# In-place hi/lo splitting of the projection and output weights, with per-half output scales, a new output-tile order and a different choice of score path

A Trainium2 kernel in Tile, reviewed for correctness before it was run.

## The reference

~~~python
import math
import jax, jax.numpy as jnp
from jax import lax
import numpy as np
D_MODEL = 1024
BATCH = 1
SEQ = 2048
DEPTH = 1
HEAD_DIM = 64
MIX_WIDTH = D_MODEL
POOL_WIDTH = MIX_WIDTH // 4
POOL_GROUPS = 4
POOL_GROUP_DIM = POOL_WIDTH // POOL_GROUPS
POOL_WINDOWS = (2, 4, 8, 16)
FOX_WIDTH = MIX_WIDTH // 2
FOX_HEADS = FOX_WIDTH // HEAD_DIM
MEM_HEADS = 4
MEM_WIDTH = MEM_HEADS * HEAD_DIM
N_MEM = 256
Q_BLOCK = 128
EPS = 1e-6
SPLIT_SIZES = (POOL_WIDTH, POOL_WIDTH, FOX_WIDTH, FOX_WIDTH, FOX_WIDTH, FOX_HEADS, FOX_WIDTH, MEM_WIDTH, MEM_WIDTH)
IN_WIDTH = sum(SPLIT_SIZES)
kernel_name = "hymba_pool_fox_memory_layer"
def rms_norm(x, g):
    xf = x.astype(jnp.float32)
    y = xf * lax.rsqrt(jnp.mean(xf * xf, axis=-1, keepdims=True) + EPS)
    return (y * g.astype(jnp.float32)).astype(x.dtype)
def split_cols(proj):
    parts, off = [], 0
    for w in SPLIT_SIZES:
        parts.append(proj[..., off:off + w])
        off += w
    return parts
def to_heads(t, n_heads):
    b, s, _ = t.shape
    return t.reshape(b, s, n_heads, HEAD_DIM).transpose(0, 2, 1, 3)
def from_heads(t):
    b, h, s, d = t.shape
    return t.transpose(0, 2, 1, 3).reshape(b, s, h * d)
def pool_mixer(u, w_pool, scale):
    b, s, _ = u.shape
    uf = u.reshape(b, s, POOL_GROUPS, POOL_GROUP_DIM).astype(jnp.float32)
    csum = jnp.cumsum(uf, axis=1)
    pos = jnp.arange(1, s + 1, dtype=jnp.float32)
    pooled = []
    for g, w in enumerate(POOL_WINDOWS):
        cg = csum[:, :, g]
        lag = jnp.pad(cg, ((0, 0), (w, 0), (0, 0)))[:, :s]
        count = jnp.minimum(pos, float(w))
        pooled.append((cg - lag) / count[None, :, None])
    pooled = jnp.stack(pooled, axis=2)
    d = (pooled - uf).astype(u.dtype)
    y = jnp.einsum('bsgc,gce->bsge', d, w_pool).reshape(b, s, POOL_WIDTH)
    return y * scale
def fox_attention(q, k, v, logf):
    b, h, s, dh = q.shape
    n_blocks = s // Q_BLOCK
    F = jnp.cumsum(logf.astype(jnp.float32), axis=-1)
    qb = q.reshape(b, h, n_blocks, Q_BLOCK, dh).transpose(2, 0, 1, 3, 4)
    Fb = F.reshape(b, h, n_blocks, Q_BLOCK).transpose(2, 0, 1, 3)
    pos_k = jnp.arange(s)
    scale = 1.0 / math.sqrt(dh)
    def block(args):
        qi, Fi, i = args
        logits = jnp.einsum('bhqd,bhkd->bhqk', qi, k).astype(jnp.float32) * scale
        logits = logits + Fi[..., None] - F[:, :, None, :]
        pos_q = i * Q_BLOCK + jnp.arange(Q_BLOCK)
        causal = pos_k[None, :] <= pos_q[:, None]
        logits = jnp.where(causal, logits, -1e30)
        p = jax.nn.softmax(logits, axis=-1)
        return jnp.einsum('bhqk,bhkd->bhqd', p.astype(v.dtype), v)
    out = lax.map(block, (qb, Fb, jnp.arange(n_blocks)))
    return out.transpose(1, 2, 0, 3, 4).reshape(b, h, s, dh)
def memory_attention(q, k, v):
    scale = 1.0 / math.sqrt(q.shape[-1])
    logits = jnp.einsum('bhqd,bhmd->bhqm', q, k).astype(jnp.float32) * scale
    p = jax.nn.softmax(logits, axis=-1)
    return jnp.einsum('bhqm,bhmd->bhqd', p.astype(v.dtype), v)
def setup_inputs(seed: int = 0) -> dict:
    key = jax.random.key(seed)
    ks = jax.random.split(key, 16)
    f32 = jnp.float32
    x = jax.random.normal(ks[0], (BATCH, SEQ, D_MODEL), f32)
    mem = jax.random.normal(ks[1], (BATCH, N_MEM, D_MODEL), f32)
    norm_g = 1.0 + 0.02 * jax.random.normal(ks[2], (DEPTH, D_MODEL), f32)
    w_in = jax.random.normal(ks[3], (DEPTH, D_MODEL, IN_WIDTH), f32) * D_MODEL ** -0.5
    b_f = 1.0 + 4.0 * jax.random.uniform(ks[4], (DEPTH, FOX_HEADS), f32)
    w_pool = jax.random.normal(ks[5], (DEPTH, POOL_GROUPS, POOL_GROUP_DIM, POOL_GROUP_DIM), f32) * POOL_GROUP_DIM ** -0.5
    pool_scale = 1.0 + 0.02 * jax.random.normal(ks[6], (DEPTH, POOL_WIDTH), f32)
    fox_q_g = 1.0 + 0.02 * jax.random.normal(ks[7], (DEPTH, HEAD_DIM), f32)
    fox_k_g = 1.0 + 0.02 * jax.random.normal(ks[8], (DEPTH, HEAD_DIM), f32)
    mem_norm_g = 1.0 + 0.02 * jax.random.normal(ks[9], (DEPTH, D_MODEL), f32)
    w_mem_kv = jax.random.normal(ks[10], (DEPTH, D_MODEL, 2 * MEM_WIDTH), f32) * D_MODEL ** -0.5
    mem_q_g = 1.0 + 0.02 * jax.random.normal(ks[11], (DEPTH, HEAD_DIM), f32)
    mem_k_g = 1.0 + 0.02 * jax.random.normal(ks[12], (DEPTH, HEAD_DIM), f32)
    w_out = jax.random.normal(ks[13], (DEPTH, MIX_WIDTH, D_MODEL), f32) * MIX_WIDTH ** -0.5
    return {"x": x, "mem": mem, "norm_g": norm_g, "w_in": w_in, "b_f": b_f,
            "w_pool": w_pool, "pool_scale": pool_scale, "fox_q_g": fox_q_g,
            "fox_k_g": fox_k_g, "mem_norm_g": mem_norm_g, "w_mem_kv": w_mem_kv,
            "mem_q_g": mem_q_g, "mem_k_g": mem_k_g, "w_out": w_out}
def reference(x, mem, norm_g, w_in, b_f, w_pool, pool_scale, fox_q_g, fox_k_g,
              mem_norm_g, w_mem_kv, mem_q_g, mem_k_g, w_out):
    for l in range(DEPTH):
        h = rms_norm(x, norm_g[l])
        proj = jnp.einsum('bsd,de->bse', h, w_in[l])
        u_a, g_a, q_b, k_b, v_b, f_b, g_b, q_m, g_m = split_cols(proj)
        y_a = pool_mixer(u_a, w_pool[l], pool_scale[l])
        q = rms_norm(to_heads(q_b, FOX_HEADS), fox_q_g[l])
        k = rms_norm(to_heads(k_b, FOX_HEADS), fox_k_g[l])
        v = to_heads(v_b, FOX_HEADS)
        logf = jax.nn.log_sigmoid((f_b + b_f[l]).astype(jnp.float32)).transpose(0, 2, 1)
        y_b = from_heads(fox_attention(q, k, v, logf))
        mem_n = rms_norm(mem, mem_norm_g[l])
        kv = jnp.einsum('bmd,de->bme', mem_n, w_mem_kv[l])
        k_m = rms_norm(to_heads(kv[..., :MEM_WIDTH], MEM_HEADS), mem_k_g[l])
        v_m = to_heads(kv[..., MEM_WIDTH:], MEM_HEADS)
        q_mh = rms_norm(to_heads(q_m, MEM_HEADS), mem_q_g[l])
        y_m = from_heads(memory_attention(q_mh, k_m, v_m))
        mixed = jnp.concatenate([y_a * jax.nn.silu(g_a),
                                 y_b * jax.nn.silu(g_b),
                                 y_m * jax.nn.silu(g_m)], axis=-1)
        x = x + jnp.einsum('bse,ed->bsd', mixed, w_out[l])
    return x
_drawn_inputs = setup_inputs
def setup_inputs(seed=0):
    import zlib
    import numpy as np
    out = dict(_drawn_inputs(seed))
    spreads = {}
    factors = {'norm_g': 6.214,
     'pool_scale': 8.0,
     'fox_q_g': 8.0,
     'fox_k_g': 8.0,
     'mem_norm_g': 8.0,
     'mem_q_g': 8.0,
     'mem_k_g': 8.0}
    for name, (base, spread) in spreads.items():
        noise = np.random.default_rng([zlib.crc32(name.encode()), seed]).standard_normal(out[name].shape)
        drawn = base * np.exp(spread * noise) if base else spread * noise
        out[name] = __import__('jax').numpy.asarray(drawn.astype(out[name].dtype))
    for name, factor in factors.items():
        out[name] = (out[name] * factor).astype(out[name].dtype)
    return out
~~~

## The kernel before

This version passed the check below.

Parts that the change does not touch are left out, as marked.

~~~python
import heapq
import math
from collections import defaultdict
from contextlib import ExitStack
import concourse.bass as bass
import concourse.tile as tile
from concourse import mybir
from concourse._compat import with_exitstack
F32 = mybir.dt.float32
F16 = mybir.dt.float16
BF16 = mybir.dt.bfloat16
AF = mybir.ActivationFunctionType
ALU = mybir.AluOpType
AX = mybir.AxisListType
PSUM = bass.MemoryType.PSUM
DRAM = bass.MemoryType.DRAM
S, D, P = 2048, 1024, 128
KT = D // P
TB = 512
NJ = S // TB
HB = 256
NSW = 4
HD = 64
NM = 256
EPS = 1e-6
WINDOWS = (2, 4, 8, 16)
WA = 512
HK = 1024
WB = 256
NF = 8
LN_P = math.log(256.0)
FAR = 1e30
VW = 132
ONE = 2.0 ** 14
MAX_ROW = 96
COST = {"A": (0.08, 0.00086), "V": (0.07, 0.00105), "G": (0.1, 0.002), "C": (0.07, 0.00053), "S": (0.0, 1.0 / 330e3)}
SEM = 0.2
DGE = (0.45, 0.625)
DGE_GAP = (0.05, 0.67)
DGE_AHEAD = 1.4
DMA_START, DMA_LAT = 0.57, 0.5
MARGIN = 0
PATIENCE = {"A": 6, "V": 6, "S": 3}
BACKLOG = 1.5
class Order:
# ... lines 46 to 74 left out
    def sooner(self, n, *engs):
        return min(engs, key=lambda e: max(self.now, self.free["V" if e == "C" else e]) + COST[e][0] + COST[e][1] * n)
    def calm(self, eng, slack=0.0):
        end = self.now + PATIENCE[eng]
        while self.now < end and self.free[eng] > self.now + slack:
            yield max(self.now + slack - self.free[eng] - 0.01, self.now - end - 0.01)
    def at(self, t):
        if t > self.now:
            yield self.now - t
    def until(self, cond):
        while not cond():
            yield -0.05
# ... lines 87 to 129 left out
    def pair(self, lead, follow, lag):
        a, b = [lead, 0.0, 0.0], [follow, 0.0, 0.0]
        live = [a, b]
        while live or self.heap:
# ... lines 134 to 142 left out
            step = next(e[0], None)
            if step is None:
                live.remove(e)
                continue
            e[2], c = step
            if c < 0:
                e[1] = self.now - c
            else:
                self.pe(c)
def units(gen, start, total, span=1.0):
    done = 0.0
    for c in gen:
        done += max(c, 0.0)
        yield start + span * min(1.0, done / total), c
def chain(*gens):
    for g in gens:
        yield from g
class Layer:
    DEEP = 7
    AHEAD = 1
    BUFS = {
        "x": 3, "st": 4, "w": 2, "b": 2, "pj": 2, "qk": 2, "pv": 2, "p32": 3, "ph": 9, "pt": 6, "qkr": 2, "qsq": 2,
        "gate": 7, "z": 3, "kk": 1, "Q": 2, "cs": 2, "pw": 1, "hy": 3, "mz": 2, "band": 1, "rx": 4, "cs2": 2, "early": 3, "late": 2, "scaled": 1,
    }
    def __init__(self, ctx, tc, a):
        self.tc, self.nc, self.a = tc, tc.nc, a
        self.o = Order(self.BUFS)
        pool = lambda name, bufs, **k: ctx.enter_context(tc.tile_pool(name=name, bufs=bufs, **k))
        self.const = pool("const", 1)
        self.wp = pool("wp", 2)
        self.xp = pool("xp", self.BUFS["x"])
        self.st = pool("st", self.BUFS["st"])
        self.kv = pool("kv", 1)
        self.wk = pool("wk", 2)
# ... lines 177 to 182 left out
    def setup(self):
        nc, a, c = self.nc, self.a, self.const
        self.cols = c.tile([P, 2 * KT + NF], F32, name="cols")
        nc.scalar.dma_start(self.cols, a["norm_gs"])
        self.g_col, self.mg_col = self.cols[:, 0:KT], self.cols[:, KT:2 * KT]
        self.ones32 = c.tile([P, P], F32, name="ones32")
        nc.vector.memset(self.ones32, 1.0)
        self.mhalf = c.tile([P, 2 * 5], F32, name="mhalf")
        nc.vector.memset(self.mhalf, -0.5)
        self.tri = c.tile([P, P], F32, name="tri")
        self.mask = c.tile([P, P], BF16, name="mask")
        self.identb = c.tile([P, P], BF16, name="identb")
        self.identh = c.tile([P, P], F16, name="identh")
        self.bf = self.cols[:, 2 * KT:]
        self.gqk = c.tile([P, 3, HD], F32, name="gqk")
        self.SA, self.SB, self.hA, self.hB, self.eA, self.eB = (
            c.tile([P, NSW + 1], F32, name=n) for n in ("SA", "SB", "hA", "hB", "eA", "eB")
        )
        self.Sz = c.tile([P, NSW], F32, name="Sz_p")
        self.Ug = c.tile([P, KT], F32, name="Ug")
        self.So = c.tile([P, 1], F32, name="So_p")
        self.U = c.tile([P, KT], F32, name="U_p")
        kv = self.kv
        self.K, self.V, self.Q = [], [], []
        for i in range(NJ + 1):
            self.K.append(kv.tile([P, 2, 2, TB], F16, name=f"k{i}"))
        for i in range(NJ + 2):
            self.V.append(kv.tile([P, 4, 2, VW], F16, name=f"v{i}"))
        for i in range(2):
            self.Q.append(kv.tile([P, 2, 3, TB], F16, name=f"q{i}"))
        self.Km = kv.tile([P, 2, 4, NM], F16, name="km")
        self.Vm = kv.tile([P, 2, 4, VW], F16, name="vm")
        self.kk = kv.tile([P, 2, 4, P], F16, name="kk")
        self.qq = kv.tile([P, 3, 4, P], F16, name="qq")
        self.mz = [kv.tile([P, 4, P], F16, name=f"mz{i}") for i in range(2)]
        for m in self.mz:
            nc.gpsimd.memset(m, 0.0)
        self.lnp = c.tile([P, 1], F32, name="lnp")
        nc.vector.memset(self.lnp, LN_P)
        self.fd = self.dr.tile([3 * NF, S], F16, name="fd")
        self.Fc = c.tile([P, NF], F32, name="Fcarry")
# ... lines 224 to 226 left out
        self.xd = [self.dr.tile([P, 2, 2, KT, P], F16, name=f"xd{b}") for b in range(S // HB)]
        self.md = [self.dr.tile([P, NSW, 2, 2, 2, P], F16, name=f"md{b}") for b in range(S // HB)]
# ... lines 229 to 231 left out
    def consts(self):
# ... lines 233 to 235 left out
        sq, gg = (self.pp.tile([P, 4, P], F32, tag="p32", bufs=self.BUFS["p32"], name=f"c{i}") for i in range(2))
# ... lines 237 to 251 left out
        self.done.add("consts")
    def transpose(self, out, src):
        self.nc.sync.dma_start_transpose(
            out.rearrange("p a (t c) -> p (a t) c", c=P), src.rearrange("p a t c -> p (a t c)")
        )
    def copy(self, out, src, n):
        self.nc.sync.dma_start(out, src)
        return self.o.use("S", n)
    def wait(self, key):
        return self.o.until(lambda: key in self.done)
    def prep_x(self, b, mem=False):
# ... lines 263 to 269 left out
        X = box["X"] = self.xp.tile([P, 2, 2, KT, P], F16, tag="x", name=f"x{tag}")
# ... lines 271 to 283 left out
    def prep_rows(self, box, b, t, mem, tag, left):
# ... lines 285 to 289 left out
        xr = self.st.tile([P, D], F32, tag="st", name=f"xr{tag}{t}")
        if not early and not late:
            xs = self.st.tile([P, 2, D], F16, tag="st", name=f"xs{tag}{t}")
# ... lines 293 to 295 left out
        if mem:
            yield from self.wait(("hi", 1, 1))
        elif (b, t) == (1, 1):
            yield from self.wait(("b0", "hi", 5))
        if early:
            et = yield from o.take("early")
            xs = self.early[et[0][1] % len(self.early)]
        if late:
            yield from self.wait("mw used")
            et = yield from o.take("late")
            xs = self.late[et[0][1] % 2]
        rt = yield from o.take("rx")
        ss = self.sm.tile([P, 1], F32, tag="ss_x", bufs=4, name=f"ss{tag}{t}")
        r = self.sm.tile([P, 1], F32, tag="r_x", bufs=4, name=f"r{tag}{t}")
# ... lines 310 to 348 left out
    def load_x(self, p, b):
        o = self.o
        tk = yield from o.take("x")
        X = self.xp.tile([P, 2, 2, KT, P], F16, tag="x", name=f"x{p}_{b}")
# ... lines 353 to 357 left out
    def col_scale(self, acc, n, tag, gs, undo, half=None, eps=None, gk=None):
        nc, o = self.nc, self.o
        ct = yield from o.take("cs")
        s1 = self.sm.tile([P, 1], F32, tag="cs1", name=f"cs1{tag}")
# ... lines 362 to 364 left out
        tp = self.ps_pv.tile([P, TB], F32, tag="pv", name=f"csp{tag}")
        nc.tensor.matmul(tp[:, 0:1], self.ones32, s1, start=True, stop=True)
        yield 0.06
        s2 = self.sm.tile([P, 1], F32, tag="cs2", name=f"cs2{tag}")
        nc.vector.tensor_scalar(s2, tp[:, 0:1], 1e-30, None, op0=ALU.add)
        s3 = self.sm.tile([P, 1], F32, tag="cs3", name=f"cs3{tag}")
# ... lines 371 to 378 left out
        if eps is not None:
            g2 = self.sm.tile([P, 1], F32, tag="wt", name=f"wt{tag}")
# ... lines 381 to 385 left out
        o.give(ct)
    def split_how(self, tag, kt):
        if tag == "a0":
            return (None if kt < 3 else "b0scale", False) if kt not in (1, 3, 5) else (None, True)
        return None, False
    def split_w(self, hi, lo, src, scale, then=None, mid=None, after=None, pooled=False):
        nc, o = self.nc, self.o
        nc.scalar.activation(hi, src, AF.Identity, scale=scale)
        n = src.shape[-1]
        t = o.use("A", 1.2 * n)
        def low():
# ... lines 397 to 399 left out
            if after:
                yield from self.wait(after)
            if pooled:
                nc.gpsimd.tensor_tensor(src, src, scale.broadcast_to([P, n]), op=ALU.mult)
# ... lines 404 to 413 left out
    def prep_cols(self, src, n, gcol, tag, undo, half, eps, out, key=None, extra=None, keep=None, pace=1.0):
# ... lines 415 to 419 left out
        acc = self.sm.tile([P, KT], F32, tag="wacc", name=f"wacc{tag}")
        box = {}
        def fetch(i, phase):
            if keep is not None:
                w, tk = keep[i], []
            else:
                tk = yield from o.take("st")
                w = self.st.tile([P, per, 1024 // per], F32, tag="st", name=f"w{phase}{tag}{i}")
# ... lines 428 to 453 left out
        gs = self.sm.tile([P, 1], F32, tag="wgs", name=f"wgs{tag}")
# ... lines 455 to 457 left out
        gk = self.sm.tile([P, KT], F32, tag="wgk", name=f"wgk{tag}")
# ... lines 459 to 462 left out
        if key:
            self.W[key] = (hi, lo)
        for i in range(ni):
            if i + 1 < ni:
                o.spawn(fetch(i + 1, 1))
            yield from arrive(1, i)
            w, tk = box.pop((1, i))
            for k in range(per):
                kt = i * per + k
                def then(kt=kt, i=i, tk=tk):
                    left.remove(kt)
                    self.done.add((tag, kt))
                    if not any(x // per == i for x in left):
                        o.give(tk)
                yield from o.calm("A")
                mid = lambda kt=kt: self.done.add((tag, "hi", kt))
                self.split_w(hi[kt][:, :n], lo[kt][:, :n], w[:, k, :n], gk[:, kt:kt + 1], then, mid, *self.split_how(tag, kt))
                yield -max(pace, 0.3)
        yield from o.until(lambda: not left)
        o.give(wt)
    def w_tiles(self, tag, names, ncol, slot, key):
        def gen():
            self.W[("ticket",) + key] = yield from self.o.take(slot)
            ts = [self.wp.tile([P, KT, ncol], F16, tag=n, name=f"{n}{tag}") for n in names]
            self.W[("tiles",) + key] = ts
            return tuple([t[:, k] for k in range(KT)] for t in ts)
        return gen
    def prep_a(self, p, pace=1.0):
        keep = None
        if p == 0:
            keep = [k.rearrange("p a b c -> p (a b c)").bitcast(F32).rearrange("p (k c) -> p k c", c=WA) for k in self.K[1:5]]
        c = slice(p, p + 1)
        yield from self.prep_cols(
            self.a["w_a"][p], WA, self.g_col, f"a{p}", self.SA[:, c], self.hA[:, c], self.eA[:, c],
            self.w_tiles(p, ("ah", "al"), WA, "w", ("a", p)), key=("a", p), keep=keep, pace=pace,
        )
        self.done.add(("a", p))
    def prep_b(self, p, pace=1.0):
        nc, a, o = self.nc, self.a, self.o
        c = slice(p, p + 1)
        n = 192 + (NF if p == 0 else 0)
        keep = None
        if p == 0:
            keep = [
                q.rearrange("p a b c -> p (a b c)").bitcast(F32)[:, :4 * n].rearrange("p (k c) -> p k c", c=n) for q in self.Q
            ]
        yield from self.prep_cols(
            a["w_b"][p], n, self.g_col, f"b{p}", self.SB[:, c], self.hB[:, c], self.eB[:, c],
            self.w_tiles(p, ("bh", "bl"), WB + NF, "b", ("b", p)), key=("b", p), extra=a["w_f"] if p == 0 else None, keep=keep,
            pace=pace,
        )
        self.done.add(("b", p))
    def prep_z(self, p):
        nc, a, o = self.nc, self.a, self.o
        c = slice(p, p + 1)
        if p > 0:
            yield from o.until(lambda: ("b", p) in self.W)
        pt = yield from o.take("pw")
        pw = self.sm.tile([HD, 2, HD], F32, tag="pw", bufs=1, name=f"pw{p}")
        nc.sync.dma_start(pw[:, 0, :], a["w_pool"][p])
        nc.sync.dma_start(pw[:, 1, :], a["pool_scale"][p:p + 1, :].partition_broadcast(HD).squeeze(1))
        st = yield from o.take("st")
        ut = self.st.tile([P, D], F32, tag="st", name=f"ut{p}")
        nc.sync.dma_start(ut[0:HD], a["w_uT"][p])
        yield from o.at(o.use("S", 1 << 18))
        nc.vector.tensor_tensor(pw[:, 0, :], pw[:, 0, :], pw[:, 1, :], op=ALU.mult)
        yield from o.at(o.use("V", HD))
        tk = yield from o.take("pv")
        zp = self.ps_pv.tile([P, TB], F32, tag="pv", name=f"zp{p}")
        for kt in range(KT):
            nc.tensor.matmul(
                zp[:, kt * HD:(kt + 1) * HD], ut[0:HD, kt * P:(kt + 1) * P], pw[:, 0, :], start=True, stop=True
            )
        yield 0.9
        o.give(st)
        o.give(pt)
        if p == 0:
            wk = yield from o.take("p32")
            wz = self.pp.tile([P, KT, HD], F32, tag="p32", bufs=self.BUFS["p32"], name=f"wz{p}")
        else:
            wk = yield from o.take("st")
            wz = self.st.tile([P, KT, HD], F32, tag="st", name=f"wz{p}")
        nc.vector.tensor_tensor(
            wz, zp.rearrange("p (k c) -> p k c", c=HD), self.g_col.unsqueeze(2).broadcast_to([P, KT, HD]), op=ALU.mult
        )
        acc = self.sm.tile([P, 1], F32, tag="zacc", name=f"zacc{p}")
        nc.vector.tensor_reduce(acc, wz, axis=AX.XY, op=ALU.max, apply_absolute_value=True)
        yield from o.at(o.use("V", 2 * TB))
        o.give(tk)
        gz = self.sm.tile([P, 1], F32, tag="wgz", name=f"wgz{p}")
        yield from self.col_scale(acc, 1, f"z{p}", gz, self.Sz[:, c])
        yield from o.until(lambda: ("b", p) in self.W)
        hi, lo = self.W[("tiles", "b", p)]
        nx = 192 + (NF if p == 0 else 0)
        hi, lo = hi[:, :, nx:nx + HD], lo[:, :, nx:nx + HD]
        nc.scalar.activation(hi, wz, AF.Identity, scale=gz)
        yield from o.at(o.use("A", 1.1 * TB))
        nc.vector.scalar_tensor_tensor(lo, wz, gz, hi, op0=ALU.mult, op1=ALU.subtract)
        yield from o.at(o.use("V", TB + 60))
        o.give(wk)
        self.done.add(("z", p))
        bt = yield from o.take("band")
        bd = self.sm.tile([P, 4, P], F16, tag="band", bufs=1, name=f"band{p}")
# ... lines 566 to 568 left out
    def prep_wout(self):
        nc, a, o = self.nc, self.a, self.o
        u = self.U
        lo, hi = slice(0, 64), slice(64, 128)
        for p in range(NSW):
            c = slice(p, p + 1)
            c0, c1 = slice(2 * p, 2 * p + 1), slice(2 * p + 1, 2 * p + 2)
            mul = lambda out, x, f, y: nc.vector.scalar_tensor_tensor(out, x, f, y, op0=ALU.mult, op1=ALU.mult)
            mul(u[:, c0], self.SA[:, c], 2.0 ** 41, self.SA[:, c])
            mul(u[lo, c1], self.SB[lo, c], 2.0 ** 42, self.Sz[lo, c])
            mul(u[hi, c1], self.SB[hi, c], 2.0 ** 41, self.SA[hi, NSW:NSW + 1])
            o.use("V", 1, 0.2)
        wt = yield from o.take("cs2")
        acc = self.sm.tile([P, KT], F32, tag="wacc", name="oacc")
        for kt in range(KT):
            st = yield from o.take("st")
            w = self.st.tile([P, D], F32, tag="st", name=f"oq{kt}")
            yield from o.calm("S", BACKLOG)
            yield from o.at(self.copy(w, a["w_o"][kt * P:(kt + 1) * P, :], 1 << 19))
            nc.vector.tensor_reduce(acc[:, kt:kt + 1], w, axis=AX.X, op=ALU.max, apply_absolute_value=True)
            yield from o.at(o.use("V", D))
            o.give(st)
            yield -2.0
        nc.vector.tensor_tensor(acc, acc, u, op=ALU.mult)
        o.use("V", KT)
        gs = self.sm.tile([P, 1], F32, tag="wgs", name="ogs")
        yield from self.col_scale(acc, KT, "o", gs, self.So, gk=(u, self.Ug))
        nc.vector.tensor_scalar(self.So, self.So, 256.0, None, op0=ALU.mult)
        yield from o.at(o.use("V", 1, 0.2))
        o.give(wt)
    def split_wout(self, half, pace=1.0):
        nc, a, o = self.nc, self.a, self.o
        box = {}
        def fetch(k2):
            st = yield from o.take("st")
            w = self.st.tile([P, 2, WA], F32, tag="st", name=f"ow{half}{k2}")
            rows = a["w_o"][2 * k2 * P:(2 * k2 + 2) * P, half * WA:(half + 1) * WA]
            yield from o.calm("S", BACKLOG)
            yield from o.at(self.copy(w, rows.rearrange("(k p) c -> p k c", p=P), 1 << 19))
            box[k2] = (w, st)
        for k2 in range(KT // 2):
            o.spawn(fetch(k2))
        hi, lo = yield from self.w_tiles(f"o{half}", ("ah", "al"), WA, "w", ("o", half))()
        self.W[("o", half)] = (hi, lo)
        for kt in range(KT):
            yield from o.until(lambda: kt // 2 in box)
            w, st = box[kt // 2]
            def then(kt=kt, st=st):
                self.done.add((f"o{half}", kt))
                if (f"o{half}", kt ^ 1) in self.done:
                    o.give(st)
            self.split_w(hi[kt], lo[kt], w[:, kt % 2, :], self.Ug[:, kt:kt + 1], then)
            yield -pace
    def mm3(self, out, X, t, hi, lo, ncol, tag=None, key=None):
        nc = self.nc
        if key:
            yield from self.wait(key)
        for kt in range(KT):
            if tag:
                yield from self.wait((tag, kt))
            for i, (l, r) in enumerate(((0, hi), (0, lo), (1, hi))):
                rows = X[:, t, l, kt, :] if len(X.shape) == 5 else X[:, kt // 2, t, l, kt % 2, :]
                nc.tensor.matmul(
                    out, rows, r[kt][:, :ncol], start=(kt == 0 and i == 0), stop=(kt == KT - 1 and i == 2)
                )
            if kt % 2:
                yield 6 * (ncol / 2400.0 + 0.004)
    def mm_first(self, outs, X, hi):
        nc = self.nc
        late = 2
        for kt in range(KT + late):
            for t, k in ((0, kt), (1, kt - late)):
                if 0 <= k < KT:
                    if t == 0:
                        yield from self.wait(("a0", "hi", k))
                    elif k == 0:
                        yield from self.wait(("x", 0, 1))
                    for l in range(2):
                        nc.tensor.matmul(outs[t], X[:, t, l, k, :], hi[k], start=(k == 0 and l == 0), stop=False)
                    yield 2 * (WA / 2400.0 + 0.004)
    def mm_last(self, out, X, t, lo):
        for k in range(KT):
            yield from self.wait(("a0", k))
            self.nc.tensor.matmul(out, X[:, t, 0, k, :], lo[k], start=False, stop=(k == KT - 1))
            if k % 2:
                yield 2 * (WA / 2400.0 + 0.004)
    def mem_weights(self):
        c = slice(NSW, NSW + 1)
        raw = [t.rearrange("p (i k) c -> p i k c", i=2) for t in self.raw_m]
        keep = [r[:, i] for r in raw for i in range(2)]
        def tiles():
            yield from self.wait(("a", 0))
            ks = [k.rearrange("p a b c -> p (a b) c") for k in self.K[1:5]]
            return [ks[k // 4][:, k % 4] for k in range(KT)], [ks[2 + k // 4][:, k % 4] for k in range(KT)]
        yield from self.prep_cols(
            self.a["w_mkv"], WA, self.mg_col, "m", self.SA[:, c], self.hA[:, c], self.eA[:, c], tiles, key="m", keep=keep, pace=0.5
        )
        self.o.give(self.raw_t)
# ... lines 667 to 673 left out
    def mem_heads(self):
        nc, o = self.nc, self.o
        c = slice(NSW, NSW + 1)
        yield from self.wait("mw")
        yield from o.until(lambda: "mem" in self.X)
        X, xt = self.X.pop("mem")
        hi, lo = self.W["m"]
        rt = yield from o.take("p32", 2)
        kr, sq = (self.pp.tile([P, 2, 4, HD], F32, tag="p32", bufs=self.BUFS["p32"], name=f"kmr{i}") for i in range(2))
# ... lines 683 to 699 left out
        for t in range(2):
            tk = yield from o.take("pj")
            pj = self.ps_pj.tile([P, TB], F32, tag="pj", name=f"mpj{t}")
# ... lines 703 to 706 left out
        def rest():
            yield from o.until(lambda: not left)
            ss = self.sm.tile([P, 2, 4], F32, tag="ssm", name="ssm")
# ... lines 710 to 712 left out
            rr = self.sm.tile([P, 2, 4], F32, tag="rrm", name="rrm")
# ... lines 714 to 721 left out
            kk = self.pp.tile([P, 4, 2, P], F16, tag="ph", bufs=self.BUFS["ph"], name="kkm")
# ... lines 723 to 740 left out
    def proj(self, p, j):
        nc, o = self.nc, self.o
        n = p * NJ + j
        V = self.V[n % (NJ + 2)]
        zt = yield from o.take("z")
        z = self.wk.tile([P, 2, 4, HD], F16, tag="z", bufs=self.BUFS["z"], name=f"z{p}{j}")
        nb = WB + (NF if p == 0 else 0)
        fz = None
        if p == 0:
            fz = self.sm.tile([P, 4, NF], F32, tag="fz", name=f"fz{j}")
# ... lines 751 to 754 left out
        for half in range(2):
# ... lines 756 to 760 left out
            raw = self.wk.tile([P, 2, 5, HD], F32, tag="qkr", name=f"raw{tag}")
            ss = self.sm.tile([P, 2, 5], F32, tag="ss", name=f"ss{tag}")
            gate = self.wk.tile([P, 2, 4 * HD], F32, tag="gate", bufs=self.BUFS["gate"], name=f"gate{tag}")
# ... lines 764 to 768 left out
            if n == 0 and half == 0:
                first = []
                for u in range(2):
                    tk = yield from o.take("pj")
                    first.append((self.ps_pj.tile([P, TB], F32, tag="pj", name=f"pa{p}{j}{u}"), tk))
                yield from self.wait(("x", 0, 0))
                yield from self.mm_first([f[0] for f in first], X, hi)
            for u in range(2):
# ... lines 777 to 780 left out
                else:
                    tk = yield from o.take("pj")
                    pj = self.ps_pj.tile([P, TB], F32, tag="pj", name=f"pa{p}{j}{t}")
# ... lines 784 to 787 left out
                sqs.append(self.wk.tile([P, 5, HD], F32, tag="qsq", name=f"sq{tag}{u}"))
                o.spawn(self.evac_a(p, t, pj, tk, raw[:, u], sqs[u], V, gate[:, u], lambda u=u, left=left: left.remove((0, u))), SEM)
            yield from self.wait(("b", p))
            yield from self.wait(("z", p))
            hi, lo = self.W[("b", p)]
            for u in range(2):
                t = 2 * half + u
                tk = yield from o.take("pj")
                pj = self.ps_pj.tile([P, TB], F32, tag="pj", name=f"pb{p}{j}{t}")
# ... lines 797 to 808 left out
    def free_x(self, p, b, xt):
        o = self.o
        if p == 0:
            yield from self.wait(("xd", b))
        o.give(xt)
        nxt = p * 2 * NJ + b + 3
        if 2 * NJ <= nxt < NSW * 2 * NJ:
            yield from self.load_x(*divmod(nxt, 2 * NJ))
    def evac_a(self, p, t, pj, tk, raw, sq, V, gate, fin):
        nc, o = self.nc, self.o
        q = pj[:, 0:256].rearrange("p (h d) -> p h d", d=HD)
# ... lines 820 to 834 left out
        fin()
    def evac_b(self, p, t, pj, nb, tk, raw, sq, gate, z, fz, fin):
        nc, o = self.nc, self.o
        nc.scalar.activation(gate[:, 128:256], pj[:, 0:128], AF.Tanh, scale=self.hB[:, p:p + 1])
# ... lines 839 to 859 left out
    def qk_norm(self, n, half, raw, ss, sqs, left, tickets, normed):
        nc, o = self.nc, self.o
        p, j = divmod(n, NJ)
        yield from self.wait("consts")
        yield from o.until(lambda: not left)
        for u in range(2):
# ... lines 866 to 872 left out
        rr = self.sm.tile([P, 2, 5], F32, tag="rr", name=f"rr{n}{half}")
# ... lines 874 to 906 left out
    def transpose_in(self, n, gates, normed):
        nc, o = self.nc, self.o
        p, j = divmod(n, NJ)
        if p == 0:
            yield from self.wait(("forget", j))
        yield from o.until(lambda: 0 in normed and 1 in normed)
        if n > 0:
            yield from self.wait("mem")
        else:
            yield from self.wait(("x", 1, 0))
            yield from self.wait(("x", 1, 1))
            yield from self.wait(("x", "mem", 0))
            yield from self.wait(("x", "mem", 1))
        qt = yield from o.take("Q")
        if n >= NJ + 1:
            yield from o.until(lambda: self.scored >= (n - NJ - 1) // NJ * NJ + NJ)
        Q, K = self.Q[n % 2], self.K[n % (NJ + 1)]
# ... lines 924 to 948 left out
    def forget(self, j, fz, left):
        nc, o = self.nc, self.o
        yield from o.until(lambda: not any(i for i, _ in left))
        az = self.sm.tile([P, 4, NF], F32, tag="faz", name=f"faz{j}")
        lf = self.sm.tile([P, 4, NF], F32, tag="flf", name=f"flf{j}")
# ... lines 954 to 963 left out
        fp = self.ps_pv.tile([P, 5, NF], F32, tag="pv", name=f"fp{j}")
# ... lines 965 to 971 left out
        F = self.sm.tile([P, 4, NF], F32, tag="fF", name=f"fF{j}")
        pc = self.sm.tile([P, 4, NF, 3], F16, tag="fpc", name=f"fpc{j}")
# ... lines 974 to 982 left out
        ft = self.ps_pv.tile([3 * NF, TB], F32, tag="pv", name=f"ft{j}")
# ... lines 984 to 988 left out
        fs = self.sm.tile([3 * NF, TB], F16, tag="fs", bufs=1, name=f"fs{j}")
# ... lines 990 to 1003 left out
    def cut(self, piece):
        parts, room = [], 0
        for i, k0, w, off in piece:
            for b in range(0, w, TB):
                bw = min(TB, w - b)
                if bw > room:
                    parts.append([])
                    room = TB
                parts[-1].append((i, k0 + b, bw, off + b))
                room -= bw
        return parts
    def turned(self, j, h):
        return h == 2 or j < 2
    def columns(self, j, h):
        if h == 2:
            return [[[(0, 0, TB)], [(1, 0, TB)]]]
# ... lines 1020 to 1022 left out
    def turned_scores(self, n, h, piece, qk):
# ... lines 1024 to 1026 left out
        Q1, Q2 = self.Q[n % 2][:r, 0, h], self.Q[n % 2][:, 1, h]
        kw = dict(skip_group_check=True)
        cost = 0.0
        for b, bank in enumerate(piece):
            at = b * TB
            for i, (kb, q0, w) in enumerate(bank):
                ks = slice(kb % 4 * P, kb % 4 * P + P)
                if h < 2:
                    K = self.K[(p * NJ + kb // 4) % (NJ + 1)]
# ... lines 1036 to 1047 left out
    def peak(self, n, h, c, piece, qk, tk, head):
# ... lines 1049 to 1073 left out
        mp = self.ps_pv.tile([P, TB], F32, tag="pv", name=f"mp{n}{h}")
# ... lines 1075 to 1084 left out
    def spread(self, n, h, c, piece, qk, tk, head):
# ... lines 1086 to 1088 left out
        for b, ((k, sub), place) in enumerate(zip(subs, places)):
            w = sum(x[2] for x in sub)
            ht = yield from o.claim(place[1])
            hl = self.pp.tile([P, 2 * TB], F16, tag="ph", bufs=self.BUFS["ph"], name=f"ph{n}{h}{k}")
            pt = yield from o.claim(place[0])
            p32 = self.pp.tile([P, TB], F32, tag="p32", bufs=self.BUFS["p32"], name=f"p{n}{h}{k}")
# ... lines 1095 to 1099 left out
        o.give(tk)
    def scores(self, n, h, piece, qk, peak=False):
        nc = self.nc
        p, j = divmod(n, NJ)
# ... lines 1104 to 1130 left out
    def soften(self, job):
# ... lines 1132 to 1151 left out
        for sub, place in zip(subs, places):
            ht = yield from o.claim(place[1])
            hl = self.pp.tile([P, 2 * TB], F16, tag="ph", bufs=self.BUFS["ph"], name=f"ph{n}{h}{sub[0]}")
            pt = yield from o.claim(place[0])
            p32 = self.pp.tile([P, TB], F32, tag="p32", bufs=self.BUFS["p32"], name=f"p{n}{h}{sub[0]}")
# ... lines 1157 to 1165 left out
        if g and i1 == 4:
            al = head["al"] = self.sm.tile([P, 4], F32, tag="al", bufs=3, name=f"al{n}{h}")
# ... lines 1168 to 1172 left out
    def halves(self, n, h, c, w, p32, pt, hl, ht, place, head):
# ... lines 1174 to 1183 left out
        T = self.pp.tile([P, 8, P], F16, tag="pt", bufs=self.BUFS["pt"], name=f"pt{n}{h}{c}")
# ... lines 1185 to 1189 left out
    def weigh(self, job):
# ... lines 1191 to 1196 left out
        if g not in head["pv"]:
            tk = yield from o.take("pv")
            head["pv"][g] = (self.ps_pv.tile([P, 4, HD + 1], F32, tag="pv", name=f"pv{n}{h}{g}"), tk)
# ... lines 1200 to 1222 left out
    def part(self, n, h, head):
# ... lines 1224 to 1226 left out
        y = self.sm.tile([P, 4, HD + 1], F32, tag="hy", bufs=self.BUFS["hy"], name=f"hy{n}{h}")
# ... lines 1228 to 1232 left out
    def finish(self, n, h, head):
# ... lines 1234 to 1237 left out
        rs = self.sm.tile([P, 4], F32, tag="rs", name=f"rs{n}{h}")
# ... lines 1239 to 1245 left out
        else:
            yt = yield from o.take("hy")
            y = self.sm.tile([P, 4, HD + 1], F32, tag="hy", bufs=self.BUFS["hy"], name=f"hy{n}{h}")
# ... lines 1249 to 1265 left out
    def attention(self):
# ... lines 1267 to 1294 left out
        def open_head(head):
            n, h = head["n"], head["h"]
            head["mn"] = self.sm.tile([P, 2, 4], F32, tag="mn", bufs=4, name=f"mn{n}{h}")
            if not head["turned"]:
                head["nm"] = self.sm.tile([P, 2, 4], F32, tag="nm", bufs=4, name=f"nm{n}{h}")
# ... lines 1300 to 1304 left out
        while todo:
# ... lines 1306 to 1326 left out
            qk = self.ps_qk.tile([P, 1024], F32, tag="qk", name=f"q{n}{h}{len(step['todo'])}_{len(step['rest'])}")
# ... lines 1328 to 1365 left out
    def store_mixed(self, n, gates):
        nc, o = self.nc, self.o
        p, j = divmod(n, NJ)
        for h in range(3):
            yield from self.wait(("y", n, h))
        for u, (g, gt) in enumerate(gates):
            places = [o.reserve(tag) for tag in ("ph", "pt")]
            mt = yield from o.claim(places[0])
            m = self.pp.tile([P, 2, 2, 4 * HD], F16, tag="ph", bufs=self.BUFS["ph"], name=f"mh{n}{u}")
# ... lines 1375 to 1380 left out
            T = self.pp.tile([P, 2, 2, 2, P], F16, tag="pt", bufs=self.BUFS["pt"], name=f"mt{n}{u}")
# ... lines 1382 to 1388 left out
    def pool_mix(self, p, j, gates):
# ... lines 1390 to 1395 left out
        y = self.ps_pv.tile([P, 4, HD], F32, tag="pv", name=f"y{p}{j}")
# ... lines 1397 to 1425 left out
    def load_mixed(self, b):
        o = self.o
        yield from self.wait(("mixed", (NSW - 1) * NJ + b // 2))
        xt = yield from o.take("x")
        X = self.xp.tile([P, NSW, 2, 2, 2, P], F16, tag="x", name=f"om{b}")
        yield from o.at(self.copy(X, self.md[b], 1 << 20))
        self.X[("o", b)] = (X, xt)
    def residual(self, b, half, box):
        o = self.o
        st = yield from o.take("st")
        xr = self.st.tile([P, 2, WA], F32, tag="st", name=f"xo{b}{half}")
        src = self.a["x"][b * HB:(b + 1) * HB, half * WA:(half + 1) * WA]
        yield from o.at(self.copy(xr, src.rearrange("(t p) c -> p t c", p=P), 1 << 19))
        box["x"] = (xr, st)
    def outproj(self, b, half, ahead):
        nc, a, o = self.nc, self.a, self.o
        boxes = self.boxes
        for i in ahead:
            boxes[i] = {}
            o.spawn(chain(self.wait(("o1" if i[1] else "o0", KT - 1)), self.residual(*i, boxes[i])))
        yield from o.until(lambda: ("o", b) in self.X)
        X, xt = self.X[("o", b)]
        cs = slice(half * WA, (half + 1) * WA)
        yield from o.until(lambda: ("o", half) in self.W)
        hi, lo = self.W[("o", half)]
        box = boxes[(b, half)]
        def evac(t, pj, tk):
            yield from o.until(lambda: "x" in box)
            xr, st = box["x"]
            nc.vector.scalar_tensor_tensor(xr[:, t, :], pj, self.So, xr[:, t, :], op0=ALU.mult, op1=ALU.add)
            yield from o.at(o.use("V", WA))
            o.give(tk)
            row = b * HB + t * P
            yield from o.at(self.copy(a["out"][row:row + P, cs], xr[:, t, :], 1 << 18))
            if t == 1:
                o.give(st)
        for t in range(2):
            tk = yield from o.take("pj")
            pj = self.ps_pj.tile([P, TB], F32, tag="pj", name=f"po{b}{half}{t}")
            yield from self.mm3(pj, X, t, hi, lo, WA, f"o{half}" if (f"o{half}", KT - 1) not in self.done else None)
            o.spawn(evac(t, pj, tk), SEM)
        if half:
# ... lines 1468 to 1470 left out
    def lead(self):
        n_steps = NSW * NJ
        o = self.o
        for n in range(n_steps):
            p, j = divmod(n, NJ)
            if p < NSW - 1:
                if j == 1:
                    o.spawn(chain(self.prep_b(p + 1, 1.5), self.prep_a(p + 1, 1.0 if p == 0 else 3.0)))
# ... lines 1479 to 1484 left out
            yield from units(self.proj(p, j), n, 30.8)
            if n == 0:
                yield from units(self.mem_heads(), 1, 10.3, 0.01)
        order = [(0, 0), (1, 0), (0, 1), (1, 1)] + [(b, half) for b in range(2, 2 * NJ) for half in range(2)]
        for i, (b, half) in enumerate(order):
            ahead = order[:3] if i == 0 else order[i + 2:i + 3]
            yield from units(self.outproj(b, half, ahead), n_steps + 0.325 * i, 10.25, 0.325)
    def warm_up(self):
        nc, o = self.nc, self.o
        yield from self.wait(("hi", 0, 0))
        w = self.early[0][:, 0, :TB]
        tk = yield from o.take("pj")
        pj = self.ps_pj.tile([P, TB], F32, tag="pj", name="warm_pj")
        for i in range(13):
            nc.tensor.matmul(pj, w[:, :P], w, start=True, stop=True)
        yield 3.0
        o.give(tk)
    def build(self):
        o = self.o
        with self.tc.manual_schedule():
            self.setup()
            self.raw_t = o.first("w")
            bt = o.first("b")
            self.late = [k.rearrange("p a b c -> p (a b c)").rearrange("p (i c) -> p i c", i=2) for k in self.K[NJ - 1:]]
            self.early = [self.K[0].rearrange("p a b c -> p (a b c)").rearrange("p (i c) -> p i c", i=2)]
            for n in ("bh", "bl"):
                t = self.wp.tile([P, KT, WB + NF], F16, tag=n, name=f"raw{n}")
                self.early.append(t.rearrange("p a b -> p (a b)")[:, :2 * D].rearrange("p (i c) -> p i c", i=2))
            self.raw_m = [self.wp.tile([P, 4, WA], F32, tag=n, name=f"raw{n}") for n in ("ah", "al")]
            o.spawn(self.warm_up())
            o.spawn(self.prep_x(0))
            o.spawn(self.prep_a(0, 0.0), 0.1)
            o.spawn(self.consts(), 0.2)
            o.spawn(chain(self.wait(("xt", 0, 1)), self.prep_b(0, 0.0)))
            o.spawn(chain(self.wait(("xt", 0, 1)), self.prep_x(1)))
            o.spawn(self.prep_z(0), 0.3)
            o.spawn(self.mem_weights(), 26.0)
            o.spawn(self.prep_x(0, mem=True), 15.0)
            o.spawn(self.prep_x(2), 25.0)
            o.spawn(chain(self.wait(("x", "mem", 0)), self.wait(("x", "mem", 1)), o.done(lambda: o.give(bt))))
            o.pair(self.lead(), self.follow(), 1.1)
@with_exitstack
# ... lines 1527 to 1564 left out
def kernel(**inputs):
# ... lines 1566 to 1569 left out
    a = {
        n: nc.dram_tensor(f"in_{n}", v.shape, mybir.dt.from_np(v.dtype), kind="ExternalInput").ap() for n, v in arrays.items()
    }
    a["out"] = nc.dram_tensor("out_0_dram", (S, D), F32, kind="ExternalOutput").ap()
# ... lines 1574 to 1578 left out
~~~

## The change

Weights for passes 1 to 3 and for the output projection are loaded as fp32 straight into the tile that will hold their fp16 hi/lo parts. The raw rows sit one row ahead, so splitting row `kt` overwrites only raw row `kt - 1`, which has already been consumed. This removes the staging tiles and the second read of each weight from DRAM, and each half of the output weight gets its own scale. Output blocks run three deep on the first half while the second half's weights arrive, one `ph` buffer pays part of the SBUF cost, and only the memory head keeps the transposed score path.

~~~diff
--- before.py
+++ after.py
@@ -160,9 +160,9 @@
 class Layer:
     DEEP = 7
     AHEAD = 1
     BUFS = {
-        "x": 3, "st": 4, "w": 2, "b": 2, "pj": 2, "qk": 2, "pv": 2, "p32": 3, "ph": 9, "pt": 6, "qkr": 2, "qsq": 2,
+        "x": 3, "st": 4, "w": 2, "b": 2, "pj": 2, "qk": 2, "pv": 2, "p32": 3, "ph": 8, "pt": 6, "qkr": 2, "qsq": 2,
         "gate": 7, "z": 3, "kk": 1, "Q": 2, "cs": 2, "pw": 1, "hy": 3, "mz": 2, "band": 1, "rx": 4, "cs2": 2, "early": 3, "late": 2, "scaled": 1,
     }
     def __init__(self, ctx, tc, a):
         self.tc, self.nc, self.a = tc, tc.nc, a
@@ -198,10 +198,10 @@
         self.SA, self.SB, self.hA, self.hB, self.eA, self.eB = (
             c.tile([P, NSW + 1], F32, name=n) for n in ("SA", "SB", "hA", "hB", "eA", "eB")
         )
         self.Sz = c.tile([P, NSW], F32, name="Sz_p")
-        self.Ug = c.tile([P, KT], F32, name="Ug")
-        self.So = c.tile([P, 1], F32, name="So_p")
+        self.Ug = c.tile([P, 2, KT], F32, name="Ug")
+        self.So = c.tile([P, 2], F32, name="So_p")
         self.U = c.tile([P, KT], F32, name="U_p")
         kv = self.kv
         self.K, self.V, self.Q = [], [], []
         for i in range(NJ + 1):
@@ -479,24 +479,72 @@
                 self.split_w(hi[kt][:, :n], lo[kt][:, :n], w[:, k, :n], gk[:, kt:kt + 1], then, mid, *self.split_how(tag, kt))
                 yield -max(pace, 0.3)
         yield from o.until(lambda: not left)
         o.give(wt)
-    def w_tiles(self, tag, names, ncol, slot, key):
+    def w_tiles(self, tag, name, ncol, slot, key):
         def gen():
             self.W[("ticket",) + key] = yield from self.o.take(slot)
-            ts = [self.wp.tile([P, KT, ncol], F16, tag=n, name=f"{n}{tag}") for n in names]
-            self.W[("tiles",) + key] = ts
-            return tuple([t[:, k] for k in range(KT)] for t in ts)
+            t = self.wp.tile([P, KT + 1, 2, ncol], F16, tag=name, name=f"{name}{tag}")
+            self.W[("tiles",) + key] = [t[:, 0:KT, i] for i in range(2)]
+            self.W[("raw",) + key] = self.raw_rows(t)
+            return tuple([t[:, k, i] for k in range(KT)] for i in range(2))
         return gen
+    def raw_rows(self, t):
+        return t[:, 1:KT + 1].rearrange("p k i c -> p k (i c)").bitcast(F32)
+    def split_own(self, src, n, gcol, tag, undo, half, eps, out, key, pace, after=None, gk=None):
+        nc, o = self.nc, self.o
+        per = 4 if n <= 256 else 2
+        ni = KT // per
+        hi, lo = yield from out()
+        raw = self.W[("raw",) + key]
+        if after:
+            yield from self.wait(after)
+        wt = yield from o.take("cs2")
+        acc = self.sm.tile([P, KT], F32, tag="wacc", name=f"wacc{tag}")
+        here = set()
+        def fetch():
+            for i in range(ni):
+                ks = slice(i * per, (i + 1) * per)
+                yield from o.calm("S", BACKLOG)
+                t = self.copy(
+                    raw[:, ks, :n], src[i * per * P:(i + 1) * per * P, :].rearrange("(k p) c -> p k c", p=P), per * n * 512
+                )
+                o.spawn(o.done(lambda i=i: here.add(i)), t - o.now)
+        o.spawn(fetch())
+        for i in range(ni):
+            yield from o.until(lambda: i in here)
+            yield from o.calm("V")
+            ks = slice(i * per, (i + 1) * per)
+            nc.vector.tensor_reduce(acc[:, ks], raw[:, ks, :n], axis=AX.X, op=ALU.max, apply_absolute_value=True)
+            o.use("V", per * n)
+            yield -pace
+        gs = self.sm.tile([P, 1], F32, tag="wgs", name=f"wgs{tag}")
+        if gk is None:
+            gk = self.sm.tile([P, KT], F32, tag="wgk", name=f"wgk{tag}")
+        nc.vector.tensor_tensor(acc, acc, gcol, op=ALU.mult)
+        o.use("V", KT)
+        yield from self.col_scale(acc, KT, tag, gs, undo, half, eps, (gcol, gk))
+        self.W[key] = (hi, lo)
+        for kt in range(KT):
+            if kt:
+                yield from self.wait((tag, kt - 1))
+            yield from o.calm("A")
+            then = lambda kt=kt: self.done.add((tag, kt))
+            self.split_w(hi[kt][:, :n], lo[kt][:, :n], raw[:, kt, :n], gk[:, kt:kt + 1], then)
+            yield -max(pace, 0.3)
+        yield from self.wait((tag, KT - 1))
+        o.give(wt)
     def prep_a(self, p, pace=1.0):
         keep = None
         if p == 0:
             keep = [k.rearrange("p a b c -> p (a b c)").bitcast(F32).rearrange("p (k c) -> p k c", c=WA) for k in self.K[1:5]]
         c = slice(p, p + 1)
-        yield from self.prep_cols(
-            self.a["w_a"][p], WA, self.g_col, f"a{p}", self.SA[:, c], self.hA[:, c], self.eA[:, c],
-            self.w_tiles(p, ("ah", "al"), WA, "w", ("a", p)), key=("a", p), keep=keep, pace=pace,
-        )
+        out = self.w_tiles(p, "wa", WA, "w", ("a", p))
+        args = (self.a["w_a"][p], WA, self.g_col, f"a{p}", self.SA[:, c], self.hA[:, c], self.eA[:, c], out)
+        if p == 0:
+            yield from self.prep_cols(*args, key=("a", p), keep=keep, pace=pace)
+        else:
+            yield from self.split_own(*args, ("a", p), pace)
         self.done.add(("a", p))
     def prep_b(self, p, pace=1.0):
         nc, a, o = self.nc, self.a, self.o
         c = slice(p, p + 1)
@@ -505,13 +553,14 @@
         if p == 0:
             keep = [
                 q.rearrange("p a b c -> p (a b c)").bitcast(F32)[:, :4 * n].rearrange("p (k c) -> p k c", c=n) for q in self.Q
             ]
-        yield from self.prep_cols(
-            a["w_b"][p], n, self.g_col, f"b{p}", self.SB[:, c], self.hB[:, c], self.eB[:, c],
-            self.w_tiles(p, ("bh", "bl"), WB + NF, "b", ("b", p)), key=("b", p), extra=a["w_f"] if p == 0 else None, keep=keep,
-            pace=pace,
-        )
+        out = self.w_tiles(p, "wb", WB + NF, "b", ("b", p))
+        args = (a["w_b"][p], n, self.g_col, f"b{p}", self.SB[:, c], self.hB[:, c], self.eB[:, c], out)
+        if p == 0:
+            yield from self.prep_cols(*args, key=("b", p), extra=a["w_f"], keep=keep, pace=pace)
+        else:
+            yield from self.split_own(*args, ("b", p), pace)
         self.done.add(("b", p))
     def prep_z(self, p):
         nc, a, o = self.nc, self.a, self.o
         c = slice(p, p + 1)
@@ -550,9 +599,9 @@
         yield from o.at(o.use("V", 2 * TB))
         o.give(tk)
         gz = self.sm.tile([P, 1], F32, tag="wgz", name=f"wgz{p}")
         yield from self.col_scale(acc, 1, f"z{p}", gz, self.Sz[:, c])
-        yield from o.until(lambda: ("b", p) in self.W)
+        yield from o.until(lambda: ("b", p) in (self.done if p else self.W))
         hi, lo = self.W[("tiles", "b", p)]
         nx = 192 + (NF if p == 0 else 0)
         hi, lo = hi[:, :, nx:nx + HD], lo[:, :, nx:nx + HD]
         nc.scalar.activation(hi, wz, AF.Identity, scale=gz)
@@ -573,53 +622,19 @@
         for p in range(NSW):
             c = slice(p, p + 1)
             c0, c1 = slice(2 * p, 2 * p + 1), slice(2 * p + 1, 2 * p + 2)
             mul = lambda out, x, f, y: nc.vector.scalar_tensor_tensor(out, x, f, y, op0=ALU.mult, op1=ALU.mult)
-            mul(u[:, c0], self.SA[:, c], 2.0 ** 41, self.SA[:, c])
-            mul(u[lo, c1], self.SB[lo, c], 2.0 ** 42, self.Sz[lo, c])
-            mul(u[hi, c1], self.SB[hi, c], 2.0 ** 41, self.SA[hi, NSW:NSW + 1])
-            o.use("V", 1, 0.2)
-        wt = yield from o.take("cs2")
-        acc = self.sm.tile([P, KT], F32, tag="wacc", name="oacc")
-        for kt in range(KT):
-            st = yield from o.take("st")
-            w = self.st.tile([P, D], F32, tag="st", name=f"oq{kt}")
-            yield from o.calm("S", BACKLOG)
-            yield from o.at(self.copy(w, a["w_o"][kt * P:(kt + 1) * P, :], 1 << 19))
-            nc.vector.tensor_reduce(acc[:, kt:kt + 1], w, axis=AX.X, op=ALU.max, apply_absolute_value=True)
-            yield from o.at(o.use("V", D))
-            o.give(st)
-            yield -2.0
-        nc.vector.tensor_tensor(acc, acc, u, op=ALU.mult)
-        o.use("V", KT)
-        gs = self.sm.tile([P, 1], F32, tag="wgs", name="ogs")
-        yield from self.col_scale(acc, KT, "o", gs, self.So, gk=(u, self.Ug))
-        nc.vector.tensor_scalar(self.So, self.So, 256.0, None, op0=ALU.mult)
-        yield from o.at(o.use("V", 1, 0.2))
-        o.give(wt)
+            mul(u[:, c0], self.SA[:, c], 2.0 ** 49, self.SA[:, c])
+            mul(u[lo, c1], self.SB[lo, c], 2.0 ** 50, self.Sz[lo, c])
+            mul(u[hi, c1], self.SB[hi, c], 2.0 ** 49, self.SA[hi, NSW:NSW + 1])
+            yield from o.at(o.use("V", 1, 0.2))
+        self.done.add("U")
     def split_wout(self, half, pace=1.0):
         nc, a, o = self.nc, self.a, self.o
-        box = {}
-        def fetch(k2):
-            st = yield from o.take("st")
-            w = self.st.tile([P, 2, WA], F32, tag="st", name=f"ow{half}{k2}")
-            rows = a["w_o"][2 * k2 * P:(2 * k2 + 2) * P, half * WA:(half + 1) * WA]
-            yield from o.calm("S", BACKLOG)
-            yield from o.at(self.copy(w, rows.rearrange("(k p) c -> p k c", p=P), 1 << 19))
-            box[k2] = (w, st)
-        for k2 in range(KT // 2):
-            o.spawn(fetch(k2))
-        hi, lo = yield from self.w_tiles(f"o{half}", ("ah", "al"), WA, "w", ("o", half))()
-        self.W[("o", half)] = (hi, lo)
-        for kt in range(KT):
-            yield from o.until(lambda: kt // 2 in box)
-            w, st = box[kt // 2]
-            def then(kt=kt, st=st):
-                self.done.add((f"o{half}", kt))
-                if (f"o{half}", kt ^ 1) in self.done:
-                    o.give(st)
-            self.split_w(hi[kt], lo[kt], w[:, kt % 2, :], self.Ug[:, kt:kt + 1], then)
-            yield -pace
+        yield from self.split_own(
+            a["w_o"][:, half * WA:(half + 1) * WA], WA, self.U, f"o{half}", self.So[:, half:half + 1], None, None,
+            self.w_tiles(f"o{half}", "wa", WA, "w", ("o", half)), ("o", half), pace, "U", self.Ug[:, half],
+        )
     def mm3(self, out, X, t, hi, lo, ncol, tag=None, key=None):
         nc = self.nc
         if key:
             yield from self.wait(key)
@@ -653,10 +668,9 @@
             if k % 2:
                 yield 2 * (WA / 2400.0 + 0.004)
     def mem_weights(self):
         c = slice(NSW, NSW + 1)
-        raw = [t.rearrange("p (i k) c -> p i k c", i=2) for t in self.raw_m]
-        keep = [r[:, i] for r in raw for i in range(2)]
+        keep = [self.raw_m[:, 2 * i:2 * i + 2] for i in range(4)]
         def tiles():
             yield from self.wait(("a", 0))
             ks = [k.rearrange("p a b c -> p (a b) c") for k in self.K[1:5]]
             return [ks[k // 4][:, k % 4] for k in range(KT)], [ks[2 + k // 4][:, k % 4] for k in range(KT)]
@@ -1012,9 +1026,9 @@
                 parts[-1].append((i, k0 + b, bw, off + b))
                 room -= bw
         return parts
     def turned(self, j, h):
-        return h == 2 or j < 2
+        return h==2
     def columns(self, j, h):
         if h == 2:
             return [[[(0, 0, TB)], [(1, 0, TB)]]]
         k = 4 * j
@@ -1451,9 +1465,9 @@
         box = boxes[(b, half)]
         def evac(t, pj, tk):
             yield from o.until(lambda: "x" in box)
             xr, st = box["x"]
-            nc.vector.scalar_tensor_tensor(xr[:, t, :], pj, self.So, xr[:, t, :], op0=ALU.mult, op1=ALU.add)
+            nc.vector.scalar_tensor_tensor(xr[:, t, :], pj, self.So[:, half:half + 1], xr[:, t, :], op0=ALU.mult, op1=ALU.add)
             yield from o.at(o.use("V", WA))
             o.give(tk)
             row = b * HB + t * P
             yield from o.at(self.copy(a["out"][row:row + P, cs], xr[:, t, :], 1 << 18))
@@ -1484,9 +1498,9 @@
                     o.spawn(self.load_mixed(b))
             yield from units(self.proj(p, j), n, 30.8)
             if n == 0:
                 yield from units(self.mem_heads(), 1, 10.3, 0.01)
-        order = [(0, 0), (1, 0), (0, 1), (1, 1)] + [(b, half) for b in range(2, 2 * NJ) for half in range(2)]
+        order = [(b, half) for half in range(2) for b in range(3)] + [(b, half) for b in range(3, 2 * NJ) for half in range(2)]
         for i, (b, half) in enumerate(order):
             ahead = order[:3] if i == 0 else order[i + 2:i + 3]
             yield from units(self.outproj(b, half, ahead), n_steps + 0.325 * i, 10.25, 0.325)
     def warm_up(self):
@@ -1506,12 +1520,11 @@
             self.raw_t = o.first("w")
             bt = o.first("b")
             self.late = [k.rearrange("p a b c -> p (a b c)").rearrange("p (i c) -> p i c", i=2) for k in self.K[NJ - 1:]]
             self.early = [self.K[0].rearrange("p a b c -> p (a b c)").rearrange("p (i c) -> p i c", i=2)]
-            for n in ("bh", "bl"):
-                t = self.wp.tile([P, KT, WB + NF], F16, tag=n, name=f"raw{n}")
-                self.early.append(t.rearrange("p a b -> p (a b)")[:, :2 * D].rearrange("p (i c) -> p i c", i=2))
-            self.raw_m = [self.wp.tile([P, 4, WA], F32, tag=n, name=f"raw{n}") for n in ("ah", "al")]
+            t = self.wp.tile([P, KT + 1, 2, WB + NF], F16, tag="wb", name="rawb").rearrange("p k i c -> p (k i c)")
+            self.early += [t[:, i * 2 * D:(i + 1) * 2 * D].rearrange("p (i c) -> p i c", i=2) for i in range(2)]
+            self.raw_m = self.raw_rows(self.wp.tile([P, KT + 1, 2, WA], F16, tag="wa", name="rawa"))
             o.spawn(self.warm_up())
             o.spawn(self.prep_x(0))
             o.spawn(self.prep_a(0, 0.0), 0.1)
             o.spawn(self.consts(), 0.2)
~~~

## The check

The check is the build for the chip, then a run in the instruction-level simulator with its race detector on. The run must end, and the outputs must be finite and agree with the reference within bounds. The ways it can end:

A. it passes
B. a data race: two accesses to the same memory (SBUF, PSUM or DRAM) that nothing orders, a PSUM bank conflict among them
C. a semaphore race: a wait that different increments can meet, or an increment or clear that is not ordered with a wait and can change what the wait sees
D. deadlock or hang: instructions wait on each other for ever, whether the build finds the cycle, the simulator stops, or the run times out
E. NaN or inf turns up in an output or on the way
F. wrong values: finite, but they differ from the reference by more than the check allows
G. a read of memory that was never written or still holds another tile's data, or an access out of bounds
H. the build refuses the kernel: no space, an operand or instruction that the hardware rules do not allow, or a check of the builder such as low-precision accumulation
I. the chip stops the program with an error

## The review, before the run

**In-place split (highest risk by design).** The tile is `[P, KT + 1, 2, ncol]` F16, and `raw_rows` views rows 1..8 as F32.
- Splitting `kt` reads tile row `kt+1` and writes hi and lo into row `kt`, so no instruction overlaps its own input.
- Row `kt` held raw `kt-1`. Its last reader is the low part of `kt-1`, which is emitted before `yield from self.wait((tag, kt - 1))` returns, and Tile then orders the overwrite.
- The first hi write needs `gk`, which needs every `tensor_reduce`, so all loads have landed.
- F32 offsets are whole: row 1 starts at F16 element 1024 or 528, both even.

**Pool columns of `wb` for p > 0.** Raw row bytes 0..768 overlap hi columns 192..255 (bytes 384..512). An early z write would destroy unread raw data. The wait now uses `self.done if p else self.W`, so z writes only after all eight rows are split. For p = 0 the raw data is in `Q`, so the old condition still suffices. Columns 0..191 plus 192..255 cover the 256 read by `mm3`; for p = 0, 200 + 64 = 264.

**Start-up overlays.** The two `early` views need 2 × 2048 = 4096 of the 4752 F16 elements in `rawb`. `raw_m[:, 2*i:2*i+2]` gives four `[P, 2, 512]` F32 pieces, as before.

**Tickets.** `split_own` takes `w` or `b` first and `cs2` afterwards. `prep_z` holds `st` while waiting for `("b", p)`, but `split_own` uses no `st`, so no cycle forms. `o1` waits for the slot of `a3`, freed by the last projection, which does not depend on it. `wacc` and `wgs` are bounded by two `cs2` tickets, as before.

**Output order.** (0,0), (1,0), (2,0) precede (0,1), so three X tiles are live before one is returned; `x` has three buffers. This needs the unshown lines to load blocks 0, 1 and 2 up front, which `free_x`'s distance of 3 suggests. `ahead` still covers every entry: indices 0–2 at i = 0, then i + 2. At most a few residuals hold `st`.

**Scales.** The factor 256 moves from `So` into U (2^41→2^49, 2^42→2^50). `gs` falls by 2^8, so `Ug` is unchanged, and the undo factor rises by 2^8. `evac` uses the matching `So[:, half:half + 1]`.

**SBUF space.** `wa` grows from 32768 to 36864 B and `wb` from 16896 to 19008 B, while `ph` gives back 2048 B, for a net of about +4.2 KB. Adding up the visible tiles gives roughly 223 KB before and 227.5 KB after, against 229376 B per partition (the Trainium skill's SBUF page). The old total already exceeds 208 KiB, so this kernel evidently does not reserve the full DMA scratch. It fits, with less than 2 KB left. Keeping nine `ph` buffers would just overflow, which explains the reduction.

**Score path (least trusted).** `return h==2` sends fox heads of j = 0 and 1 through the row-wise path, which previously ran only for j ≥ 2, always with two key groups. Now a row fits in 1024 columns and there is a single group.
- `finish` has an `else` branch that allocates its own `hy`, and `al` is made only when `g` is nonzero, so a single group appears to be supported.
- Turned heads evidently need row maxima, and `scores` takes `peak=False`, so the same row layouts were probably already exercised for j < 2.
- `nm` has four buffers. With two jobs per head at j = 0 and only two `qk` tiles in PSUM, about three heads are live.

Much of this path is not shown, so some doubt stays.

**Safe.** PSUM banks are unchanged: pj 2, qk 4, pv 2. No explicit semaphores are touched. `w_tiles` has no visible caller with the old signature.

Chances: A 66%, B 1%, C 1%, D 9%, E 2%, F 6%, G 4%, H 10%, I 1%.

Forecast: A.

## The result

The version passed the check. It also gave the right result on a Trainium2 chip.

## Which parts matter

Each of these was run through the same check:

- the change without its part at lines 164 to 203 (from `"x": 3, "st": 4, "w": 2, "b": 2, "pj": 2, "qk": 2, "pv": 2, "p32": 3, `) of the kernel before: was refused by the build ("AssertionError: tensor_scalar free size mismatch: AP[0] has 1 elements per partition, AP[1] has 8 elements per partition /   line 159, in chain: yield from g /   line 633, in split_wout: yield from self.split_own(")

## Why

The version passed the check and gave the right result on a Trainium2 chip. The risky places hold for these reasons.

**In-place split.** The tile is `[P, KT + 1, 2, ncol]`, and `raw_rows` starts the F32 view at row 1.
- Raw block `kt` lies in row `kt + 1`, while its hi and lo parts go to row `kt`. No split writes the row that holds its own raw block.
- Row `kt` held raw block `kt - 1`, which is also read by the deferred low part of `kt - 1`. `yield from self.wait((tag, kt - 1))` keeps the hi write of `kt` behind that read in the order of emission, and Tile then adds the dependency.
- If the hi write of `kt` were emitted first, the low part would read fp16 bytes as fp32 over part of the row and give a wrong result, possibly not finite (not run).
- No hi write can come before the reductions. Its scale `gk` comes from `acc`, which collects the maxima of all eight raw blocks.

**Pool columns in `wb`.** For p > 0, `prep_z` writes columns 192 to 255 of all eight rows.
- In the hi part that is bytes 384 to 512 of each row, inside the 768 raw bytes that rows 1 to 7 hold. In the lo part it is bytes 912 to 1040, outside them.
- `self.W[key]` is set before the split loop, so the old condition could have let the hi write destroy raw data.
- `("b", p) in (self.done if p else self.W)` waits until `prep_b` has finished. For p = 0 the raw data lies in `Q`, so the looser condition is enough. The old wait under the new layout was not run.

**Scales per half.** `split_wout` passes `self.Ug[:, half]`, which must hold eight values for each half.
- The run with the old `BUFS`, `Ug` and `So` lines decides this. The build refused it with "tensor_scalar free size mismatch: AP[0] has 1 elements per partition, AP[1] has 8 elements per partition", inside `split_own` called from `split_wout`.
- On the old `[P, KT]` tile that index names one column, against the eight values of `U`.
- The removed multiplication of `So` by 256 reappears as 2^41 to 2^49 and 2^42 to 2^50 in `U`. `evac` reads `self.So[:, half:half + 1]`, so each half uses its own factor.

**Output order.** The order is now (0,0), (1,0), (2,0), (0,1), (1,1), (2,1), (3,0) and so on. Blocks 0, 1 and 2 are in use before (0,1) is done, and `"x": 3` provides exactly three tiles. With four blocks at the head of that order, the first half-1 block would come only after a fourth X tile, which could not be had (not run).

**Start-up overlays.** The two `early` views need 4096 of the 4752 F16 elements of `rawb`. `raw_m` yields four pieces of two 512-wide rows.

**Space.** `wa` and `wb` add 4096 and 2112 bytes per partition, and one `ph` buffer returns 2048. The passing build shows that the result fits.

**What is not settled.** The refused run restored `ph` to 9 together with the old shapes and stopped on the shape. It does not tell whether nine `ph` buffers would fit. No run isolates `return h==2`, the new order or the start-up overlays; the evidence for them is the pass of the whole and the chip run.

## On a chip

The chip run gave the right result for this version. The visible tiles add up to more than the roughly 208 KiB per partition that the Trainium skill's SBUF page leaves beside the DMA descriptor scratch, so the layout depends on that scratch not being reserved in full. Nothing shown tells whether the change made the kernel faster.

## The review in hindsight

The forecast was right. The deciding step was to work through the shared rows with numbers: "Splitting `kt` reads tile row `kt+1` and writes hi and lo into row `kt`", followed by the byte ranges of the pool columns against the 768 raw bytes. Those two steps closed the places where an in-place layout is most likely to fail, and both rest on lines of the change.

The treatment of the factor 256 was also sound, as was the match between `self.Ug[:, half]`, `self.So[:, half:half + 1]` and the new shapes. The refused run confirms that the `Ug` index and its allocation belong together.

There is one real flaw. "Keeping nine `ph` buffers would just overflow, which explains the reduction" is stated as a finding. It rests on a total given only as "roughly", and by those figures nine buffers would exceed the limit by less than 0.2 KB. The refused run stopped on a shape mismatch and does not support the claim.

"At most a few residuals hold `st`" was left without a count, although `st` has only four buffers. The outcome does not contradict it.

## What to carry to other kernels

When a scale gains a dimension, check its allocation, its producer and its consumer together; here the new index on the old allocation was refused by the build. When packed results overwrite their own raw source, write down for each row which bytes are still to be read and which wait keeps the overwrite behind the last read. Include other writers of the same tile, as with the pool columns here. A run that restores several lines and stops on one of them does not settle whether the others matter.
